# A change to a kernel

A Trainium2 kernel in raw Bass. Each change is traced through the code before it is run; then its result is given, and at the end why.

## The inputs

From the reference program:

~~~python
D_MODEL = 1024
BATCH = 1
SEQ = 512
DEPTH = 1
DEC_BATCH = 8
DEC_SEQ = 1
PAST_LEN = 1024
PAGE_SIZE = 128
MIX_WIDTH = D_MODEL
MLA_WIDTH = D_MODEL // 2
POOL_WIDTH = MIX_WIDTH - MLA_WIDTH
MLA_HEADS = 4
V_HEAD = MLA_WIDTH // MLA_HEADS
QK_NOPE = 128
QK_ROPE = 64
Q_LORA = 384
KV_LORA = 256
MLA_SCALE = (QK_NOPE + QK_ROPE) ** -0.5
Q_BLOCK = 128
POOL_WINDOWS = (2, 4, 8, 16)
POOL_GROUPS = len(POOL_WINDOWS)
POOL_GROUP_W = POOL_WIDTH // POOL_GROUPS
POOL_STATE = max(POOL_WINDOWS) - 1
N_MEM = 256
MEM_HEADS = 4
MEM_HEAD_DIM = D_MODEL // MEM_HEADS
MEM_SCALE = MEM_HEAD_DIM ** -0.5
D_FF = -(-8 * D_MODEL // (3 * 256)) * 256
IN_WIDTH = Q_LORA + KV_LORA + QK_ROPE + POOL_WIDTH
ROPE_THETA = 10000.0
EPS = 1e-6
kernel_name = "hymba_mla_pool_memxattn_step"
~~~

The reference program's inputs, by name, type and shape:

~~~text
x_prompt: float32 [1, 512, 1024]
x_sample: float32 [8, 1, 1024]
mem_prompt: float32 [1, 256, 1024]
cache_kv_latent: float32 [1, 80, 128, 256]
cache_k_rope: float32 [1, 80, 128, 64]
cache_pool: float32 [1, 8, 15, 512]
cache_mem_k: float32 [1, 8, 256, 4, 256]
cache_mem_v: float32 [1, 8, 256, 4, 256]
page_table: int32 [8, 8]
norm_mix: float32 [1, 1024]
w_in: float32 [1, 1024, 1216]
q_norm: float32 [1, 384]
w_uq: float32 [1, 384, 768]
kv_norm: float32 [1, 256]
w_uk: float32 [1, 256, 4, 128]
w_uv: float32 [1, 256, 4, 128]
w_pool: float32 [1, 4, 128, 128]
pool_scale: float32 [1, 512]
w_out: float32 [1, 1024, 1024]
norm_x: float32 [1, 1024]
mem_norm: float32 [1, 1024]
w_xq: float32 [1, 1024, 1024]
w_mk: float32 [1, 1024, 1024]
w_mv: float32 [1, 1024, 1024]
w_xo: float32 [1, 1024, 1024]
norm_ffn: float32 [1, 1024]
w_gate: float32 [1, 1024, 2816]
w_up: float32 [1, 1024, 2816]
w_down: float32 [1, 2816, 1024]
norm_final: float32 [1024]
~~~

## The kernel

This version passes the check below. Parts that the changes do not touch are left out, as marked.

~~~python
from contextlib import ExitStack
import numpy as np
import concourse.bass as bass
from concourse import mybir
F32 = mybir.dt.float32
F32R = mybir.dt.float32r
I32 = mybir.dt.int32
U32 = mybir.dt.uint32
ALU = mybir.AluOpType
ACT = mybir.ActivationFunctionType
AX = mybir.AxisListType.X
P = 128
D = 1024
KD = D // P
TP = 512
NB = 8
T = TP + NB
TH = T // 2
HALF = [(0, TH), (TH, T)]
PROMPT = [(0, TH), (TH, TP)]
# ... lines 21 to 30 left out
FF = 2816
NF = FF // P
WINDOWS = (2, 4, 8, 16)
NST = 15
EPS = 1e-6
# ... lines 36 to 56 left out
S_XQ = S_OUT + KD
MEM_TILES = ([("mm", j) for j in range(4)] + [("mv", 0, i) for i in (0, 1)] + [("mm", 4), ("mm", 5)] +
             [("mv", 1, i) for i in (0, 1)] + [("mm", 6), ("mm", 7)] + [("mv", h, i) for h in (2, 3) for i in (0, 1)])
S_MEM = S_XQ + KD
S_XO = S_MEM + len(MEM_TILES)
S_FFN = S_XO + KD
# ... lines 63 to 68 stand in the diff
           [[(0, 7), (1, 7)], [(2, 7)]], [[(3, 0), (3, 1)], [(3, 2), (3, 3)]],
           [[(3, 4), (3, 5)], [(3, 6), (3, 7)]]]
QBUF = 4
K_SLOT, V_SLOT = [0, 1, 2, 3, 5, 4, 6, 7], [2, 7, 4, 6, 8, 9, 2, 7]
ADDED = {1: 0, 2: 1, 3: 2, 6: 3}
class Order:
# ... lines 75 to 81 left out
def bank_order():
    o = [("gain",), ("xs",)] + [("xt", c) for c in range(5)]
    o += [("in", 0, f) for f in (0, 1)] + [("xt", 6), ("xt", 7), ("bc",)] + [("in", 1, f) for f in (0, 1)]
    for m in range(2, 10):
# ... lines 86 to 90 left out
        if m == 4:
            o += [("ssq", "nkv")]
# ... lines 93 to 99 left out
    o += [("ssq", "nq")]
# ... lines 101 to 115 left out
    o += [("own",)]
# ... lines 117 to 131 left out
    for m in range(KD):
        o += [("xq", m, f) for f in (0, 1)]
        if m == 0:
            o += [("ssq", "nxs")]
        if m in (2, 4, 6):
            o += [("qt", m // 2 - 1)]
        if m == 6:
            o += [("ssq", "nx")]
# ... lines 140 to 142 left out
    o += mem_scores(2) + [("mn", 2)] + turned(1) + mem_scores(3) + [("mn", 3), ("mv", 2)] + mixed(1)
    o += turned(2) + [("mv", 3)] + mixed(2) + turned(3) + [("xo", 0, 0), ("cot",)] + mixed(3)
    o += [("xo", m, f) for m in range(KD) for f in (0, 1) if m or f]
    for j in range(NF):
        o += [("g", j, 0), ("g", j, 1)]
# ... lines 148 to 158 stand in the diff
    o += [("ms", "n1"), ("n1d",), ("bc",)]
    o += [("ckv", r, f) for r in (0, 1) for f in (0, 1)]
    o += [("krx", f) for f in (0, 1)] + [("gT2",), ("cpT",)]
    o += [("up", g, f) for g in (3, 2) for f in (0, 1)]
    o += [("kr", f) for f in (0, 1)]
    o += [("ms", "nkv"), ("nkd",)]
# ... lines 165 to 167 left out
    o += [("ms", "nq"), ("rq",)]
# ... lines 169 to 181 left out
    for n, m in enumerate(OUT_ORDER):
        o += [("xo1", m, f) for f in (0, 1) if f or m >= NFIRST]
        if n == MT_AT - 3:
            o += [("ms", "mem")]
        if n == MT_AT - 2:
            o += [("memn",)]
    o += [("ms", "nxs"), ("rx",), ("ms", "nx"), ("rxp",), ("cnegm", 0), ("cmx",), ("cdiag",), ("cpn", 0), ("cdif",), ("csum",)]
    o += [("cnegm", 1), ("cpn", 1), ("cpnorm",), ("cnegm", 2), ("cnegm", 3), ("cpn", 2), ("cpn", 3)]
    o += [("xo2", m, f) for m in range(KD) for f in (0, 1)]
# ... lines 191 to 201 stand in the diff
    o += [("kr", f) for f in (0, 1)]
    o += [("c", r) for r in (0, 1)]
    o += [("pm", 3), ("pm", 2), ("pm", 1)] + [("cq", 0, f) for f in (0, 1)]
    o += [("pm", 0)] + [("cq", m, f) for m in (1, 2) for f in (0, 1)]
    o += [("py", g, f) for g in (3, 2, 1, 0) for f in (0, 1)]
# ... lines 207 to 220 left out
    o += [("mm", 6), ("mm", 7)] + pair("cpt", 1) + [("mv", 2)] + pair("cpv", 1) + pair("cpt", 2) + [("mv", 3)]
    o += pair("cpv", 2) + pair("cpt", 3) + [("cot",)] + pair("cpv", 3)
    o += [("xo2", m, f) for m in range(KD) for f in (0, 1)]
    o += [("h", j, f) for j in range(NF) for f in (0, 1)]
    return o
# ... lines 226 to 232 stand in the diff
BY_LOW = ("ot", "py", "pt", "uvs", "mt", "xq", "mv", "cpt", "cpv", "cot")
BY_VALUE = {
    "ssq": lambda norm, *f: ("ms", norm) + f,
    "gain": lambda: ("gT",), "gain2": lambda: ("gT2",), "xs": lambda: ("xs1",), "bc": lambda: ("bc",), "bk": lambda: ("c", 1, 0), "cp": lambda: ("cpT",),
    "in": in_value, "qls": lambda: ("qls",),
    "o": lambda m, f: ("xo1", m, f), "xo": lambda m, f: ("xo2", m, f),
    "g": lambda j, f: ("gv", j, f), "d": lambda m, f: ("xo3", m, f),
    "y": lambda t, k: ("y", t, k),
}
def build(nc, a, consts, outs):
# ... lines 243 to 246 left out
    with ctx:
# ... lines 248 to 259 left out
        xT = keep("xT", [KD, T])
# ... lines 261 to 263 left out
        ident = keep("ident", [P])
# ... lines 265 to 277 left out
        sq = keep("sq", [TH])
        o_tmp = where["at"]
        tmp = keep("tmp", [4, TH])
# ... lines 281 to 294 left out
        n1 = n1_all[:, 0:5]
# ... lines 296 to 328 left out
        x_nat = at("x_nat", [5, D], F32, o_ring)
# ... lines 330 to 350 left out
        x_sq = at("x_sq", [4, D], F32, a0 + KD * RB)
        x_sq2 = at("x_sq2", [D], F32, a0 + 4 * RB)
# ... lines 353 to 375 left out
        S = at("S", [TPP, SQ], F32, o_s)
# ... lines 377 to 390 left out
        m_nat = at("m_nat", [2, D], F32, g0)
        m_sq = at("m_sq", [2, D], F32, g0 + 8192)
# ... lines 393 to 397 left out
        kv_slot = [at(f"kv_slot{i}", [2, D], F32, o) for i, o in enumerate(kv_at)]
# ... lines 399 to 425 left out
        h_hi = keep("h_hi", [NF, T], F32R)
        h_lo = keep("h_lo", [NF, T], F32R)
# ... lines 428 to 431 left out
        x_rows = at("x_rows", [5, D], F32, b0)
        g_row = at("g_row", [D], F32, b0 + 5 * D * 4)
        y_ss = at("y_ss", [5, 3], F32, o_tmp)
        y_rstd = at("y_rstd", [5], F32, o_tmp + 64)
        y_first = at("y_first", [1], F32, o_tmp + 128)
        squared = at("squared", [4, 512], F32, b0 + 6 * D * 4)
        ps = ctx.enter_context(nc.psum_tensor("ps", [P, 8, 512], F32))
# ... lines 439 to 447 left out
        val = sem("val")
        hi, lo = sem("hi"), sem("lo")
        rest_hi, rest_left, rest_lo = sem("rest_hi"), sem("rest_left"), sem("rest_lo")
        root = sem("root")
# ... lines 452 to 499 left out
        y_sq = sem("y_sq")
        y_act = sem("y_act")
# ... lines 502 to 509 left out
        def full(eng, key):
            n = BANK[key]
            eng.wait_ge(bank_full[n % RING], n // RING + 1)
            return ps[:, n % RING]
# ... lines 514 to 541 left out
        def columns(w, c0, k0=0, k1=KD, n=P):
# ... lines 543 to 547 left out
        for c0 in in_cols:
# ... lines 549 to 585 left out
        def used(eng, s):
            if s >= S_DOWN:
                m, part = divmod(s - S_DOWN, 3)
                if part == 2:
                    full(eng, ("d", m, 1))
                else:
                    eng.wait_ge(down_used, 2 * m + part + 1)
# ... lines 593 to 617 left out
        def w(s, k, c0=0, n=P):
            o = k * slots[s][1] + c0
            return whi[:, s % SPL, o:o + n], wlo[:, s % SPL, o:o + n]
# ... lines 621 to 629 left out
        def rows_of(t):
            return P if t < 4 else NB
        def store_y(eng, t):
            n = rows_of(t)
            dst = y_p[0, t * P:(t + 1) * P, :] if t < 4 else y_s.rearrange("b t d -> (b t) d")
            eng.dma_start(dst, x_rows[0:n, t, :]).then_inc(y_st, 16)
        block = ctx.enter_context(nc.Block())
        @block.sync
        def _(sp):
# ... lines 639 to 645 left out
            sp.dma_start(ident[:, :], consts[:, 0:P]).then_inc(ident_in, 16)
# ... lines 647 to 662 left out
            for i in range(NPG):
                rows = slice(i * P // NPG, (i + 1) * P // NPG)
                sp.dma_start(page_ids[rows, :], a["page_table"][:, i:i + 1].rearrange("b o -> o b")
                             .to_broadcast([P // NPG, NB]), allow_slow_non_contiguous=True).then_inc(ids_in, 16)
# ... lines 667 to 704 left out
            for s in range(S_XO + 2, NSLOT):
                load_w(s)
                if s == S_DOWN + 6:
                    full(sp, ("u", NF - 1, 1))
                    sp.dma_start(g_row[:, :], a["norm_final"].rearrange("(o d) -> o d", o=1).to_broadcast([P, D])).then_inc(g_row_in, 16)
            for t in range(0, 5, 2):
                sp.wait_ge(val, VAL["yout", t] + 1)
# ... lines 712 to 717 left out
        def _(gp):
            steps, done = [0], [0]
            def step(ins):
                steps[0] += 1
                ins.then_inc(gp_step, 1)
                gp.wait_ge(gp_step, steps[0])
# ... lines 724 to 760 left out
            gp.tensor_scalar(row_ids[:, :], page_ids[:, :], float(PAGE // TPP), row_in_page[:, 0:1],
                             ALU.mult, ALU.add).then_inc(rows_known, 1)
            gp.wait_ge(rows_known, 1)
            for n, g in enumerate((3, 2, 1, 0)):
# ... lines 765 to 785 left out
                gp.tensor_tensor(made[:, win - 1:TP], made[:, win - 1:TP], ws[:, win - 1:TP], ALU.add).then_inc(pm_made, 1)
# ... lines 787 to 807 left out
            for n, (h, i) in enumerate(units()):
# ... lines 809 to 818 left out
                gp.tensor_scalar(inv_diag[i][:, :], ident[:, :], stat[:, 3, i:i + 1], 0.0, ALU.mult, ALU.add).then_inc(inv_placed, 1)
# ... lines 820 to 827 left out
            for t in (0, 1):
                gp.tensor_scalar(m_diag[:, t, :], ident[:, :], mem_ss[:, 2 + t:3 + t], 0.0, ALU.mult, ALU.add).then_inc(mem_placed, 1)
            gp.wait_ge(val, VAL["xo1", OUT_ORDER[-1], 1] + 1)
            squares("nx", "xo1", range(KD), lambda c: xT[:, c, :], accx, sqx)
            for g, halves in enumerate(SPREADS):
# ... lines 833 to 835 left out
                for i, members in enumerate(halves):
# ... lines 837 to 843 left out
                    gp.dma_start(q_by[n % QBUF][:, 0:len(members), :], rows.rearrange("h b d -> (h b) d").unsqueeze(0)
                                 .to_broadcast([P, len(members), MD])).then_inc(q_in[n % QBUF], 16)
            squares("nf", "xo2", range(KD), lambda c: xT[:, c, :])
        @block.scalar
        def _(act):
# ... lines 849 to 861 left out
            def after(key):
                act.wait_ge(val, VAL[key] + 1)
# ... lines 864 to 873 left out
            def roots(norm, t):
                after(("ms", norm) if norm in ("nkv", "mem", "nq", "nxs", "nx") else ("ms", norm, 1))
                act.activation(t, t, ACT.Sqrt).then_inc(root, 1)
# ... lines 877 to 882 left out
            def row_square(t):
                for i in (0, 1):
                    act.wait_ge(x_in[i], 16)
                act.activation(x_sq[:, min(t, 2), :], x_nat[:, t, :], ACT.Square, accum_out=n1[:, t:t + 1]).then_inc(x_squared, 1)
            act.wait_ge(n1_set, 1)
            act.activation(y_first[0:1, :], n1_all[0:1, 6:7], ACT.Sqrt).then_inc(root_ready, 1)
# ... lines 889 to 909 left out
            act.activation(x_sq[0:NB, 3, :], x_nat[0:NB, 4, :], ACT.Square, accum_out=n1[0:NB, 4:5]).then_inc(x_squared, 1)
            after(("ms", "n1"))
            act.activation(n1, n1, ACT.Sqrt).then_inc(root, 1)
            def turned_weights():
# ... lines 914 to 916 left out
                act.activation(copies[:, :, :, :], ident[:, :].rearrange("p (k x) -> p k x", x=SQ).unsqueeze(2)
                               .to_broadcast([P, P // SQ, P // SQ, SQ]), ACT.Copy).then_inc(copies_made, 1)
                act.activation(ident_r[:, :], ident[:, :], ACT.Copy).then_inc(mask_made, 1)
                act.activation(mask_r[:, :], mask[:, :], ACT.Copy, scale=1e-8).then_inc(mask_made, 1)
                act.activation(minus_r[:, :], ident[:, :], ACT.Copy, scale=-1.0).then_inc(mask_made, 1)
# ... lines 922 to 940 left out
            def query_high(h, f):
                c0, c1 = PROMPT[f]
                b = full(act, ("un", h, f))
                if f:
                    act.activation(qs[:, h, :], b[:, TH - NB:TH], ACT.Copy).then_inc(qs_raw, 1)
# ... lines 946 to 1105 left out
            for n, m in enumerate(OUT_ORDER):
# ... lines 1107 to 1111 left out
                for f, (c0, c1) in enumerate(HALF):
                    after(("xo1", m, f))
                    high(("xo1", m, f), B_hi[:, m, c0:c1], xT[:, m, c0:c1], gain(G_X + m))
                if n == MT_AT - 3:
                    roots("mem", mem_ss[:, 2:4])
# ... lines 1117 to 1121 left out
            for m in range(KD):
                split_w(S_XQ + m + 2)
                if m == 0:
                    roots("nxs", rx[:, 4:5])
# ... lines 1126 to 1129 left out
                if m == 6:
                    roots("nx", rx[:, 0:4])
# ... lines 1132 to 1140 left out
            def split_next(key):
                split_w(S_MEM + MEM_TILES.index(key) + 2)
# ... lines 1143 to 1236 left out
            for m in range(KD):
                split_w(S_XO + m + 2)
                for f, (c0, c1) in enumerate(HALF):
                    after(("xo2", m, f))
                    high(("xo2", m, f), B_hi[:, m, c0:c1], xT[:, m, c0:c1], gain(G_FFN + m))
            for j in range(NF):
                split_w(S_FFN + 2 * j + 2)
                split_w(S_FFN + 2 * j + 3)
                if j == 0:
                    roots("nf", rstd[:, :])
                for f, (c0, c1) in enumerate(HALF):
                    after(("gv", j, f))
                    act.activation(sig[:, f, :], gate[:, f, :], ACT.Sigmoid).then_inc(sig_set, 1)
                for f, (c0, c1) in enumerate(HALF):
                    after(("h", j, f))
                    high(("h", j, f), h_hi[:, j, c0:c1], hv[:, f, :])
            def row_squares(t, k, x):
                n, made = rows_of(t), 5 * k + t
                if made >= 4:
                    act.wait_ge(y_sq, made - 3)
                act.activation(squared[0:n, made % 4, 0:x.shape[1]], x[0:n], ACT.Square, accum_out=y_ss[0:n, t, k:k + 1]).then_inc(y_sq, 1)
            for m in range(KD):
                for part in range(3):
                    split_w(S_DOWN + 3 * m + part + 2)
                if m == 4:
                    act.activation(y_first[0:1, :], ones[0:1, 0:1], ACT.Sqrt).then_inc(root_ready, 1)
                if m == 5:
                    for t in range(5):
# ... lines 1265 to 1278 stand in the diff
        def _(dve):
            steps, splits, vals = [0], [0], [0]
            def step(ins):
                steps[0] += 1
                ins.then_inc(dve_step, 1)
                dve.wait_ge(dve_step, steps[0])
            def value(key, ins):
                assert VAL[key] == vals[0], key
                vals[0] += 1
                ins.then_inc(val, 1)
            def own(key):
                dve.wait_ge(val, VAL[key] + 1)
# ... lines 1291 to 1309 left out
            def inverse_rms(norm, width, dst):
                for f, (c0, c1) in enumerate(HALF):
                    b = full(dve, ("ssq", norm, f))
                    value(("ms", norm, f), dve.tensor_scalar(dst[:, c0:c1], b[:, 0:TH], 1.0 / width, EPS, ALU.mult, ALU.add))
                dve.wait_ge(root, ROOTS.index(norm) + 1)
                step(dve.reciprocal(dst[:, :], dst[:, :]))
            def add_residual(key, out_key, m, f):
                c0, c1 = HALF[f]
                b = full(dve, key)
                settle()
                ins = dve.tensor_tensor(xT[:, m, c0:c1], b[:, 0:TH], xT[:, m, c0:c1], ALU.add)
                value(out_key, ins)
            def scaled(key, dst, r, f, out_key):
                c0, c1 = HALF[f]
                b = full(dve, key)
                settle()
                ins = dve.tensor_tensor(dst, b[:, 0:TH], r[:, c0:c1], ALU.mult)
                value(out_key, ins)
            step(dve.memset(qrs[:, :, :], 0.0))
            dve.memset(n1_all, 1.0).then_inc(n1_set, 1)
            dve.wait_ge(ident_in, 16)
            dve.tensor_reduce(fold[:, :], ident[:, :].rearrange("p (g x) -> p x g", x=SQ), AX, ALU.add).then_inc(fold_set, 1)
            value(("gT",), dve.tensor_copy(gT[:, 0:KD], full(dve, ("gain",))[:, 0:KD]))
            b = full(dve, ("xs",))[:, 0:KD * NB].rearrange("p (c n) -> p c n", c=KD)
            own(("gT",))
            value(("xsg",), dve.tensor_tensor(xsg, b, gT[:, G_MIX:G_MIX + KD].unsqueeze(2).to_broadcast([P, KD, NB]), ALU.mult))
            value(("xs1",), dve.tensor_copy(xT[:, :, TP:T], b))
            low(("xs1",), B_lo[:, :, TP:T], xsg, B_hi[:, :, TP:T])
            def copy_x(c):
                value(("x1", c), dve.tensor_copy(xT[:, c, 0:TP], full(dve, ("xt", c))))
            def low_x(c):
                low(("x1", c), B_lo[:, c, 0:TP], xT[:, c, 0:TP], B_hi[:, c, 0:TP], gain(G_MIX + c))
# ... lines 1342 to 1358 left out
            dve.tensor_tensor_reduce(x_sq2[:, :], x_nat[:, 2, :], x_nat[:, 2, :], 1.0, 0.0, ALU.mult, ALU.add,
                                     n1[:, 2:3]).then_inc(x_squared, 1)
            dve.wait_ge(x_squared, 5)
            value(("ms", "n1"), dve.tensor_scalar(n1, n1, 1.0 / D, EPS, ALU.mult, ALU.add))
            dve.wait_ge(root, ROOTS.index("n1") + 1)
            step(dve.reciprocal(n1, n1))
            for t in range(4):
                dve.tensor_scalar(n1_diag[:, t, :], ident[:, :], n1[:, t:t + 1], None, ALU.mult)
            value(("n1d",), dve.tensor_scalar(n1_diag_s[0:NB, :], ident[0:NB, 0:NB], n1[0:NB, 4:5], None, ALU.mult))
            def rope(x, dst, rot_key, f, out_key):
                c0, c1 = HALF[f]
# ... lines 1370 to 1372 left out
                frees(dve.tensor_tensor(tmp[:, 1, :], b[:, 0:TH], rope_s[:, c0:c1], ALU.mult), rot_key)
                freed(dve, rot_key)
                value(out_key, dve.tensor_tensor(dst[:, c0:c1], tmp[:, 0, :], tmp[:, 1, :], ALU.add))
            def evicted(m):
                key = IN_TILES[m]
                for f, (c0, c1) in enumerate(HALF):
                    if key[0] == "cq":
                        dst = cq[:, key[1], c0:c1]
                    elif key[0] == "ckv":
                        dst = cT[:, key[1], c0:c1]
                    elif key[0] == "krx":
# ... lines 1384 to 1391 left out
            def gained(m):
                for f, (c0, c1) in enumerate(HALF):
# ... lines 1394 to 1396 left out
            for m in range(10):
# ... lines 1398 to 1405 left out
                if m == 3:
                    for g in range(4):
                        win = WINDOWS[g]
                        old = cp_T[:, g, :].rearrange("p (b t) -> p b t", b=NB)[:, :, NST - win + 1:NST]
                        dve.tensor_reduce(ps_[:, g, :], old, AX, ALU.add).then_inc(old_set, 1)
                if m == 4:
# ... lines 1412 to 1419 left out
                    b = full(dve, ("ssq", "nkv"))
                    dve.tensor_scalar(n1[0:NB, 4:5], b[0:NB, 4:5], 1.0 / KVL, EPS, ALU.mult, ALU.add).then_inc(n1_set, 1)
                    dve.wait_ge(n1_set, 2)
                    value(("ms", "nkv"), dve.tensor_scalar(n1[:, 0:4], b[:, 0:4], 1.0 / KVL, EPS, ALU.mult, ALU.add))
                    dve.wait_ge(root, ROOTS.index("nkv") + 1)
                    step(dve.reciprocal(n1, n1))
                    settle()
                    for t in range(4):
                        dve.tensor_scalar(n1_diag[:, t, :], ident[:, :], n1[:, t:t + 1], None, ALU.mult)
                    value(("nkd",), dve.tensor_scalar(n1_diag_s[0:NB, :], ident[0:NB, 0:NB], n1[0:NB, 4:5], None, ALU.mult))
# ... lines 1430 to 1454 left out
            value(("ms", "nq"), dve.tensor_scalar(rq[:, :], full(dve, ("ssq", "nq"))[:, 0:4 + NB], 1.0 / QL, EPS, ALU.mult, ALU.add))
            split_w(S_UQ + 2)
            dve.wait_ge(root, ROOTS.index("nq") + 1)
# ... lines 1458 to 1604 left out
            for n, m in enumerate(OUT_ORDER):
# ... lines 1606 to 1616 left out
                    value(("ms", "mem"), dve.tensor_scalar(mem_ss[:, 2:4], mem_ss[:, 0:2], 1.0 / D, EPS, ALU.mult, ALU.add))
                if n == MT_AT - 2:
                    dve.wait_ge(root, ROOTS.index("mem") + 1)
# ... lines 1620 to 1627 left out
            def scores_of(g):
                for i, members in enumerate(SPREADS[g]):
                    slot_ = (2 * g + i) % QBUF
                    dve.wait_ge(q_in[slot_], 16 * ((2 * g + i) // QBUF + 1))
                    for n, (h, b) in enumerate(members):
                        keys = cached(dve, b)
                        for m2 in (0, 1):
                            ins = dve.tensor_tensor_reduce(
                                prod[:, :], keys[:, m2, h * MD:(h + 1) * MD], q_by[slot_][:, n, :],
                                1.0, 0.0, ALU.mult, ALU.add, Sc[:, b, m2, h:h + 1])
                            if (n, m2) != (len(members) - 1, 1):
                                step(ins)
# ... lines 1640 to 1642 left out
            step(dve.tensor_tensor(s_sq[:, :, :], xT[:, :, TP:T], xT[:, :, TP:T], ALU.mult))
            dve.tensor_reduce(s_acc[:, :], s_sq[:, :, :].rearrange("p c b -> p b c"), AX, ALU.add).then_inc(s_summed, 1)
            for m in range(KD):
                split_w(S_XQ + m + 2)
                if m == 0:
                    b = full(dve, ("ssq", "nxs"))
                    step(dve.memset(rx[:, 4:5], 1.0))
                    value(("ms", "nxs"), dve.tensor_scalar(rx[0:NB, 4:5], b[0:NB, 0:1], 1.0 / D, EPS, ALU.mult, ALU.add))
                    dve.wait_ge(root, ROOTS.index("nxs") + 1)
                    value(("rx",), dve.reciprocal(rx[:, 4:5], rx[:, 4:5]))
                for f, (c0, c1) in enumerate(PROMPT):
                    b = full(dve, ("xq", m, f))
                    dve.wait_ge(hi, SPLIT["xq", m, f] + 1)
                    if f:
                        dve.tensor_copy(qcs[:, m, :], b[:, TH - NB:TH]).then_inc(qcs_set, 1)
                    low(("xq", m, f), q_lo[:, m, c0:c1], b[:, 0:c1 - c0], q_hi[:, m, c0:c1])
                if m == 6:
                    b = full(dve, ("ssq", "nx"))
                    value(("ms", "nx"), dve.tensor_scalar(rx[:, 0:4], b[:, 0:4], 1.0 / D, EPS, ALU.mult, ALU.add))
                    dve.wait_ge(root, ROOTS.index("nx") + 1)
                    step(dve.reciprocal(rx[:, 0:4], rx[:, 0:4]))
# ... lines 1664 to 1667 left out
            def split_next(key):
                split_w(S_MEM + MEM_TILES.index(key) + 2)
# ... lines 1670 to 1677 left out
            def cmaxes(h):
                if h == 0:
                    dve.wait_ge(rx_made, 1)
                    own(("rxp",))
                for ip in (0, 1):
                    b = full(dve, ("cs", h, ip)).rearrange("p (i m) -> p i m", i=2)
                    step(dve.reduce_max(cstat[:, 0, h % 2, 2 * ip:2 * ip + 2], b, AX))
                value(("cnegm", h), dve.tensor_tensor(cstat[:, 1, h % 2, :], cstat[:, 0, h % 2, :], x_scale[:, 1], ALU.mult))
            def normalised(h):
                for ip in (0, 1):
                    freed(dve, ("cs", h, ip))
                step(dve.reciprocal(cstat[:, 3, h % 2, :], cstat[:, 2, h % 2, :]))
                p4 = Pc[:, h % 2].rearrange("p a b m -> p (a b) m")
                value(("cpn", h), dve.tensor_tensor(p4, p4, cstat[:, 3, h % 2, :].unsqueeze(2).to_broadcast([P, 4, NMEM]), ALU.mult))
# ... lines 1692 to 1703 left out
            value(("cmx",), dve.tensor_reduce(cols[:, 3], Sc[:, :, :, :].rearrange("p b j h -> p b h j"), AX, ALU.max))
# ... lines 1705 to 1707 left out
            frees(dve.reduce_max(top, b[0:NB * NH, 0:P], AX), ("cmxt",))
            freed(dve, ("cmxt",))
            value(("cdiag",), dve.tensor_scalar(diag[0:NB * NH, :], ident[0:NB * NH, 0:NB * NH], top, None, ALU.mult))
# ... lines 1711 to 1719 left out
            value(("csum",), dve.tensor_reduce(cols[:, 6], Pcs[:, :, :, :].rearrange("p b j h -> p b h j"), AX, ALU.add))
# ... lines 1721 to 1725 left out
            ins = dve.reciprocal(cols[:, 7].rearrange("p b h -> p (b h)"), full(dve, ("ctot",))[:, 0:NB * NH])
# ... lines 1727 to 1747 left out
            for m in range(KD):
                split_w(S_XO + m + 2)
                def cross_low(f):
                    c0, c1 = HALF[f]
                    low(("xo2", m, f), B_lo[:, m, c0:c1], xT[:, m, c0:c1], B_hi[:, m, c0:c1], gain(G_FFN + m))
                for f in (0, 1):
                    add_residual(("xo", m, f), ("xo2", m, f), m, f)
# ... lines 1755 to 1759 left out
            for j in range(NF):
                split_w(S_FFN + 2 * j + 2)
                split_w(S_FFN + 2 * j + 3)
                if j == 0:
                    inverse_rms("nf", D, rstd)
                for f in (0, 1):
                    scaled(("g", j, f), gate[:, f, :], rstd, f, ("gv", j, f))
                for f, (c0, c1) in enumerate(HALF):
                    b = full(dve, ("u", j, f))
                    settle()
                    ins = dve.tensor_tensor(upv[:, f, :], b[:, 0:TH], rstd[:, c0:c1], ALU.mult)
                    frees(ins, ("u", j, f))
                    freed(dve, ("u", j, f))
                    step(dve.tensor_tensor(upv[:, f, :], upv[:, f, :], gate[:, f, :], ALU.mult))
                    dve.wait_ge(sig_set, 2 * j + f + 1)
                    value(("h", j, f), dve.tensor_tensor(hv[:, f, :], upv[:, f, :], sig[:, f, :], ALU.mult))
                for f, (c0, c1) in enumerate(HALF):
                    low(("h", j, f), h_lo[:, j, c0:c1], hv[:, f, :], h_hi[:, j, c0:c1])
            def gained_rows(t, k, width):
                n = rows_of(t)
                b = full(dve, ("y", t, k))
                dve.wait_ge(y_sq, 5 * k + t + 1)
                ins = dve.tensor_tensor(x_rows[0:n, t, 512 * k:512 * k + width], b[0:n, 0:width], g_row[0:n, 512 * k:512 * k + width], ALU.mult)
                value(("y", t, k), ins)
            dve.memset(y_ss[:, :, :], 1.0)
            for m in range(KD):
                for part in range(3):
                    split_w(S_DOWN + 3 * m + part + 2)
                if m == KD - 1:
# ... lines 1789 to 1813 stand in the diff
            uses, order = [0], bank_order()
            def out(key):
                n = BANK[key]
                assert n == uses[0], key
                uses[0] += 1
                if n >= RING:
                    freed(pe, order[n - RING])
                return ps[:, n % RING]
            def filled(ins, key):
                ins.then_inc(bank_full[BANK[key] % RING], 1)
            def after(key):
                pe.wait_ge(val, VAL[key] + 1)
            def split(key):
                pe.wait_ge(lo, SPLIT[key] + 1)
            def weights(s):
                pe.wait_ge(w_lo, 2 * (s + 1))
            def mm3(dst, left, right, first, last):
                pe.matmul(dst, left[0], right[0], start=first, stop=False)
                pe.matmul(dst, left[0], right[1], start=False, stop=False)
                return pe.matmul(dst, left[1], right[0], start=False, stop=last)
            def tile(key, s, rights, c0=0, n=TH, last_low=None):
                b = out(key)
                for k, right in enumerate(rights):
                    if last_low and k == len(rights) - 1:
                        split(last_low)
                    ins = mm3(b[:, 0:n], w(s, k, c0), right, k == 0, k == len(rights) - 1)
                filled(ins, key)
                return ins
            def sum_squares(norm, order):
                for f, (c0, c1) in enumerate(HALF):
                    pe.wait_ge(sums, 2 * order + f + 1)
                    key = ("ssq", norm, f)
                    filled(pe.matmul(out(key)[:, 0:TH], ones[:, :], acc[:, c0:c1], start=True, stop=True), key)
# ... lines 1847 to 1849 left out
            def turn_x(t, c):
                return pe.transpose(xt[c][:, t * P:(t + 1) * P], x_nat[:, t, c * P:(c + 1) * P], ident[:, :])
            pe.wait_ge(mix_in, 16)
            filled(pe.transpose(b_gain[:, 0:KD], gains[0:KD, :], ident[0:KD, 0:KD]), ("gain",))
            pe.wait_ge(xs_in, 16)
            for c in range(KD):
                ins = pe.transpose(b_xs[:, c * NB:(c + 1) * NB], x_nat[0:NB, 4, c * P:(c + 1) * P], ident[0:NB, 0:NB])
# ... lines 1857 to 1867 left out
            def in_chunk(m, k):
                split(("x1", k))
                for f, (c0, c1) in enumerate(HALF):
                    ins = mm3(in_bank[m][f][:, 0:TH], w(S_IN + m, k), (B_hi[:, k, c0:c1], B_lo[:, k, c0:c1]), k == 0, k == KD - 1)
# ... lines 1872 to 1875 left out
            weights(S_IN)
# ... lines 1877 to 1887 left out
            weights(S_IN + 1)
# ... lines 1889 to 1899 left out
            for m in range(2, 10):
                weights(S_IN + m)
                for f, (c0, c1) in enumerate(HALF):
                    ins = tile(("in", m, f), S_IN + m, [(B_hi[:, k, c0:c1], B_lo[:, k, c0:c1]) for k in range(KD)])
                if m == 2:
                    pe.wait_ge(gains_in, 16 * 7)
                    filled(pe.transpose(out(("gain2",))[:, 0:NG], gains[0:NG, :], ident[0:NG, 0:NG]), ("gain2",))
# ... lines 1907 to 1909 left out
                    for g in range(4):
                        ins = pe.transpose(b[:, g * n:(g + 1) * n], cp_nat[0:n, g * P:(g + 1) * P], ident[0:n, 0:n])
                    filled(ins, ("cp",))
                    pe.wait_ge(wuk_in, 16)
                    for h in range(NH):
                        b = out(("wuk", h))
                        for k in (0, 1):
                            ins = pe.transpose(b[:, k * P:(k + 1) * P], wuk_raw[:, k, h * P:(h + 1) * P], ident[:, :])
                        filled(ins, ("wuk", h))
                if m == 3:
                    for f, (c0, c1) in enumerate(HALF):
                        after(("krx", f))
                        filled(pe.matmul(out(("rotk", f))[:, 0:TH], perm[:, :], krx[:, c0:c1], start=True, stop=True), ("rotk", f))
                if m == 4:
                    b = out(("ssq", "nkv"))
# ... lines 1925 to 1927 left out
                    filled(pe.matmul(b[0:NB, 4:5], acc[:, TP:T], ones[:, 0:1], start=True, stop=True), ("ssq", "nkv"))
# ... lines 1929 to 1934 left out
                if m == 8:
                    after(("c", 1, 0))
                    for t in range(4):
                        b = out(("ct", t))
                        for r in (0, 1):
                            ins = pe.transpose(b[:, r * P:(r + 1) * P], cT[:, r, t * P:(t + 1) * P], ident[:, :])
                        filled(ins, ("ct", t))
                    b = out(("kt",))
                    for t in range(4):
                        ins = pe.transpose(b[:, t * RP:(t + 1) * RP], kr[0:RP, t * P:(t + 1) * P], ident[0:RP, 0:RP])
                    filled(ins, ("kt",))
                    b = out(("smp",))
                    for r in (0, 1):
                        pe.transpose(b[0:NB, r * P:(r + 1) * P], cT[:, r, TP:T], ident[:, :])
                    filled(pe.transpose(b[0:NB, KVL:KVL + RP], kr[0:RP, TP:T], ident[0:RP, 0:RP]), ("smp",))
            after(("up", 0, 1))
            b = out(("us",))
            for g in range(4):
                ins = pe.transpose(b[0:NB, g * P:(g + 1) * P], up[:, g, NST + TP:NST + T], ident[:, :])
            filled(ins, ("us",))
            b = out(("ut",))
            for g in range(4):
                ins = pe.transpose(b[0:NST, g * P:(g + 1) * P], up[:, g, TP:NST + TP], ident[:, :])
# ... lines 1958 to 1969 left out
            weights(S_UK)
            split(("c", 1))
            pe.wait_ge(mask_made, 3)
            for h in range(NH):
                b = out(("kn", h))
                held["kn", h] = b
                for r in (0, 1):
                    ins = mm3(b, w(S_UK, r, h * P), (cT_hi[:, r, :], cT_lo[:, r, :]), r == 0, r == 1)
# ... lines 1978 to 2197 left out
            def query_rows(h):
                b = out(("qt", h))
                pe.wait_ge(qcs_set, 2 * h + 2)
                for i in (0, 1):
                    ins = pe.transpose(b[0:NB, i * P:(i + 1) * P], qcs[:, 2 * h + i, :], ident[:, :])
                filled(ins, ("qt", h))
            for m in range(KD):
                weights(S_XQ + m)
                for f, (c0, c1) in enumerate(HALF):
# ... lines 2207 to 2209 left out
                if m == 0:
                    b = out(("ssq", "nxs"))
                    pe.wait_ge(s_summed, 1)
                    filled(pe.matmul(b[0:NB, 0:1], s_acc[:, :], ones[:, 0:1], start=True, stop=True), ("ssq", "nxs"))
                if m in (2, 4, 6):
                    query_rows(m // 2 - 1)
                if m == 6:
                    b = out(("ssq", "nx"))
# ... lines 2218 to 2220 left out
                    filled(ins, ("ssq", "nx"))
            def key_tile(j):
                s = S_MEM + MEM_TILES.index(("mm", j))
                weights(s)
                tile(("mm", j), s, [(mT_hi[:, k, :], mT_lo[:, k, :]) for k in range(KD)], n=NMEM)
            def key_rows(h):
                b = out(("mn", h))
                for i in (0, 1):
                    freed(pe, ("mm", 2 * h + i))
                    for t in (0, 1):
                        ins = pe.transpose(b[:, (2 * t + i) * P:(2 * t + i + 1) * P],
                                           kv_T[:, (2 * h + i) % 4, t * P:(t + 1) * P], ident[:, :])
                filled(ins, ("mn", h))
            def value_tile(h):
                b = out(("mv", h))
                for i in (0, 1):
                    s = S_MEM + MEM_TILES.index(("mv", h, i))
                    weights(s)
# ... lines 2239 to 2250 left out
            def mem_scores(h):
                split(("mm", 2 * h + 1))
                for ip in (0, 1):
                    b = out(("cs", h, ip))
                    for i in (0, 1):
                        q = slice((2 * ip + i) * P, (2 * ip + i + 1) * P)
                        for dc in (0, 1):
                            c = 2 * h + dc
                            ins = mm3(b[:, i * NMEM:(i + 1) * NMEM], (q_hi[:, c, q], q_lo[:, c, q]),
                                      (mk_hi[:, h % 2, dc, :], mk_lo[:, h % 2, dc, :]), dc == 0, dc == 1)
                    filled(ins, ("cs", h, ip))
            def turned(h):
                after(("cpn", h))
                for mb in (0, 1):
                    b = out(("cpt", h, mb))
                    for i in range(4):
                        ins = pe.transpose(b[:, i * P:(i + 1) * P], Pc[:, h % 2, i // 2, i % 2, mb * P:(mb + 1) * P], ident[:, :])
                    filled(ins, ("cpt", h, mb))
            def mixed(h):
                split(("cpt", h, 1))
                split(("mv", h))
                for dc in (0, 1):
                    b = out(("cpv", h, dc))
                    for mb in (0, 1):
                        c = slice(dc * P, (dc + 1) * P)
                        ins = mm3(b, (mv_hi[:, h % 2, mb, c], mv_lo[:, h % 2, mb, c]),
# ... lines 2277 to 2299 left out
            filled(pe.transpose(b[0:NB * NH, 0:P], cols[:, 3].rearrange("p b h -> p (b h)"), ident[:, :]), ("cmxt",))
# ... lines 2301 to 2334 left out
            weights(S_XO)
            b0_ = out(("xo", 0, 0))
            def first_cross(k0, k1):
                for k in range(k0, k1):
                    ins = mm3(b0_[:, 0:TH], w(S_XO, k), (A_hi[:, k, 0:TH], A_lo[:, k, 0:TH]), k == 0, k == KD - 1)
# ... lines 2340 to 2343 left out
            for d in (0, 1):
                ins = pe.transpose(b[:, d * P:(d + 1) * P], co_nat[:, d * P:(d + 1) * P], ident[:, :])
# ... lines 2346 to 2349 left out
            for m in range(KD):
                weights(S_XO + m)
                for f, (c0, c1) in enumerate(HALF):
                    if m or f:
                        tile(("xo", m, f), S_XO + m, A(c0, c1))
            for j in range(NF):
                for i, key in enumerate(("g", "u")):
                    s = S_FFN + 2 * j + i
                    weights(s)
                    for f, (c0, c1) in enumerate(HALF):
# ... lines 2360 to 2362 left out
                        ins = tile((key, j, f), s, B(c0, c1), last_low=("xo2", KD - 1, f) if first else None)
                    if first:
                        sum_squares("nf", 3)
            def turn_rows(key, t, chunks):
                n, c = rows_of(t), t * P
                b = out(key)
# ... lines 2369 to 2375 stand in the diff
                    weights(s)
                    for f, (c0, c1) in enumerate(HALF):
                        if m == 0 and part == 2:
                            split(("h", NF - 1, f))
                        elif m == 0:
                            split(("h", k1 - 1, f))
                        for k in range(k0, k1):
                            ins = mm3(b[f][:, 0:TH], w(s, k - k0), (h_hi[:, k, c0:c1], h_lo[:, k, c0:c1]), k == 0, k == NF - 1)
                        if part == 2:
# ... lines 2385 to 2405 stand in the diff
        "pool_scale", "w_out", "norm_x", "mem_norm", "w_xq", "w_mk", "w_mv", "w_xo", "norm_ffn", "w_gate", "w_up",
        "w_down", "norm_final"]
_OUTS = [(1, TP, D), (NB, 1, D), (1, 1, TP, KVL), (1, 1, TP, RP), (1, 1, NST, PW), (1, 1, NMEM, NH, MD),
         (1, 1, NMEM, NH, MD), (1, NB, 1, KVL), (1, NB, 1, RP), (1, NB, NST, PW)]
def constants():
# ... lines 2411 to 2445 left out
~~~

## The check

Each version is built for the chip and then run in the instruction-level simulator with its race detector on. The run must end, and the outputs must be finite and agree with the reference within bounds. A version can fail by a data race, a semaphore race, a deadlock, NaN or inf, wrong values, a read of memory that it has not written, or a refusal by the build. The simulator fills memory that was never written with NaN and refuses most reads of bytes that still belong to an earlier tile.

## Change 1, to the kernel above

~~~diff
--- before.py
+++ after.py
@@ -63,6 +63,7 @@
 S_DOWN = S_FFN + 2 * NF
 DPART = [(0, 8), (8, 16), (16, 22)]
 NSLOT = S_DOWN + 3 * KD
+Y_GROUP = [(0, 1), (2, 3, 4)]
 SPREADS = [[[(0, 0), (0, 1)], [(0, 2)]], [[(0, 3), (0, 4)], [(0, 5), (0, 6)]],
            [[(1, 0), (1, 1)], [(1, 2)]], [[(1, 3), (1, 4)], [(1, 5), (1, 6)]],
            [[(2, 0), (2, 1)], [(2, 2)]], [[(2, 3), (2, 4)], [(2, 5), (2, 6)]],
@@ -148,11 +149,11 @@
         if j == 0:
             o += [("ssq", "nf", f) for f in (0, 1)]
         o += [("u", j, 0), ("u", j, 1)]
-    for m in range(KD):
+    for m in range(KD - 1):
         o += [("d", m, f) for f in (0, 1)]
         if m == 5:
             o += [("y", t, 0) for t in range(5)]
-    o += [("y", t, 1) for t in range(5)] + [("z", 0), ("z", 1)]
+    o += [("d", KD - 1, 0)] + [("y", t, 1) for t in range(5)] + [("d", KD - 1, 1), ("z", 0), ("z", 1)]
     return o
 def val_order():
     o = [("gT",), ("xsg",), ("xs1",)] + [("x1", c) for c in range(0, KD, 2)]
@@ -191,11 +192,13 @@
     o += [("ms", "nf", f) for f in (0, 1)]
     for j in range(NF):
         o += [("gv", j, 0), ("gv", j, 1), ("h", j, 0), ("h", j, 1)]
-    for m in range(KD):
+    for m in range(KD - 1):
         o += [("xo3", m, f) for f in (0, 1)]
         if m in (5, 6):
             o += [("y", t, m - 5) for t in range(5)]
-    o += [("ms", "nz"), ("z", 0), ("z", 1), ("yinv",)] + [("yout", t) for t in (0, 2, 4)]
+    for g in (0, 1):
+        o += [("xo3", KD - 1, g), ("z", g)] + [("zs",)] * g + [("ms", "nz", g), ("yinv", g)]
+        o += [("yout", t) for t in Y_GROUP[g] if t % 2 == 0]
     return o
 def split_order():
     o = [("xs1",)] + [("x1", c) for c in range(KD)]
@@ -226,7 +229,7 @@
 def rest_order():
     return ([("kn", h) for h in range(NH)] + [("un", h, f) for h in range(NH) for f in (0, 1)] +
             [("v", t) for t in range(4)])
-ROOTS = ["n1", "nkv", "nq", "mem", "nxs", "nx", "nf", "nz"]
+ROOTS = ["n1", "nkv", "nq", "mem", "nxs", "nx", "nf", "nz0", "nz1"]
 def in_value(m, f):
     return IN_TILES[m] + (f,)
 BY_REST = ("kn", "un", "v")
@@ -1265,14 +1268,16 @@
                         row_squares(t, 0, full(act, ("y", t, 0)))
             for t in range(5):
                 row_squares(t, 1, full(act, ("y", t, 1))[:, 0:3 * P])
-            for t in range(5):
-                row_squares(t, 2, full(act, ("z", t // 4))[:, t % 4 * P:(t % 4 + 1) * P])
-            after(("ms", "nz"))
-            act.activation(y_rstd[:, :], y_rstd[:, :], ACT.Sqrt).then_inc(root, 1)
-            after(("yinv",))
-            for t in (1, 3):
+            for g, ts in enumerate(Y_GROUP):
+                for i, t in enumerate(ts):
+                    row_squares(t, 2, full(act, ("z", g))[:, i * P:(i + 1) * P])
+                after(("ms", "nz", g))
+                r = y_rstd[:, ts[0]:ts[-1] + 1]
+                act.activation(r, r, ACT.Sqrt).then_inc(root, 1)
+                after(("yinv", g))
+                t = 2 * g + 1
                 act.activation(x_rows[:, t, :], x_rows[:, t, :], ACT.Copy, scale=y_rstd[:, t:t + 1]).then_inc(y_act, 1)
-                act.wait_ge(y_act, t // 2 + 1)
+                act.wait_ge(y_act, g + 1)
                 store_y(act, t)
             assert splits[0] == len(SPLIT.at)
         @block.vector
@@ -1789,25 +1794,30 @@
                     for t in range(5):
                         gained_rows(t, 1, 3 * P)
                 for f in (0, 1):
-                    add_residual(("d", m, f), ("xo3", m, f), m, f)
+                    if m < KD - 1:
+                        add_residual(("d", m, f), ("xo3", m, f), m, f)
                 if m == 5:
                     dve.wait_ge(g_row_in, 16)
                     for t in range(5):
                         gained_rows(t, 0, 4 * P)
-            dve.wait_ge(y_sq, 15)
-            step(dve.tensor_reduce(y_rstd[:, :], y_ss[:, :, :], AX, ALU.add))
-            value(("ms", "nz"), dve.tensor_scalar(y_rstd[:, :], y_rstd[:, :], 1.0 / D, EPS, ALU.mult, ALU.add))
-            b = full(dve, ("z", 0))
-            value(("z", 0), dve.tensor_tensor(x_rows[:, 0:4, 7 * P:D], b[:, 0:4 * P].rearrange("p (t c) -> p t c", t=4),
-                                              g_row[:, 7 * P:D].unsqueeze(1).to_broadcast([P, 4, P]), ALU.mult))
-            b = full(dve, ("z", 1))
-            value(("z", 1), dve.tensor_tensor(x_rows[0:NB, 4, 7 * P:D], b[0:NB, 0:P], g_row[0:NB, 7 * P:D], ALU.mult))
-            dve.wait_ge(root, ROOTS.index("nz") + 1)
-            value(("yinv",), dve.reciprocal(y_rstd[:, :], y_rstd[:, :]))
-            own(("yinv",))
-            for t in (0, 2, 4):
-                n = rows_of(t)
-                value(("yout", t), dve.tensor_scalar(x_rows[0:n, t, :], x_rows[0:n, t, :], y_rstd[0:n, t:t + 1], None, ALU.mult))
+            for g, ts in enumerate(Y_GROUP):
+                add_residual(("d", KD - 1, g), ("xo3", KD - 1, g), KD - 1, g)
+                b = full(dve, ("z", g))
+                value(("z", g), dve.tensor_tensor(x_rows[:, 2 * g:2 * g + 2, 7 * P:D], b[:, 0:2 * P].rearrange("p (t c) -> p t c", t=2),
+                                                  g_row[:, 7 * P:D].unsqueeze(1).to_broadcast([P, 2, P]), ALU.mult))
+                if g:
+                    value(("zs",), dve.tensor_tensor(x_rows[0:NB, 4, 7 * P:D], b[0:NB, 2 * P:3 * P], g_row[0:NB, 7 * P:D], ALU.mult))
+                dve.wait_ge(y_sq, 10 + ts[-1] + 1)
+                r = y_rstd[:, ts[0]:ts[-1] + 1]
+                step(dve.tensor_reduce(r, y_ss[:, ts[0]:ts[-1] + 1, :], AX, ALU.add))
+                value(("ms", "nz", g), dve.tensor_scalar(r, r, 1.0 / D, EPS, ALU.mult, ALU.add))
+                dve.wait_ge(root, ROOTS.index(f"nz{g}") + 1)
+                value(("yinv", g), dve.reciprocal(r, r))
+                own(("yinv", g))
+                for t in ts:
+                    if t % 2 == 0:
+                        n = rows_of(t)
+                        value(("yout", t), dve.tensor_scalar(x_rows[0:n, t, :], x_rows[0:n, t, :], y_rstd[0:n, t:t + 1], None, ALU.mult))
             assert splits[0] == len(SPLIT.at) and vals[0] == len(VAL.at)
         @block.tensor
         def _(pe):
@@ -2369,7 +2379,13 @@
                 for i, m in enumerate(chunks):
                     ins = pe.transpose(b[0:n, i * P:(i + 1) * P], xT[:, m, c:c + n], ident[:, :])
                 filled(ins, key)
-            for m in range(KD):
+            def turn_last(g):
+                b = out(("z", g))
+                for i, t in enumerate(Y_GROUP[g]):
+                    n, c = rows_of(t), t * P
+                    ins = pe.transpose(b[0:n, i * P:(i + 1) * P], xT[:, KD - 1, c:c + n], ident[:, :])
+                filled(ins, ("z", g))
+            for m in range(KD - 1):
                 b = [out(("d", m, f)) for f in (0, 1)]
                 for part, (k0, k1) in enumerate(DPART):
                     s = S_DOWN + 3 * m + part
@@ -2385,21 +2401,29 @@
                             filled(ins, ("d", m, f))
                     if part < 2:
                         ins.then_inc(down_used, 1)
-                    if (m, part) == (KD - 1, 1):
-                        after(("xo3", KD - 2, 1))
-                        for t in range(5):
-                            turn_rows(("y", t, 1), t, range(4, 7))
                 if m == 5:
                     after(("xo3", 3, 1))
                     for t in range(5):
                         turn_rows(("y", t, 0), t, range(4))
+            for f, (c0, c1) in enumerate(HALF):
+                b = out(("d", KD - 1, f))
+                for part, (k0, k1) in enumerate(DPART):
+                    s = S_DOWN + 3 * (KD - 1) + part
+                    if f == 0:
+                        weights(s)
+                    for k in range(k0, k1):
+                        ins = mm3(b[:, 0:TH], w(s, k - k0), (h_hi[:, k, c0:c1], h_lo[:, k, c0:c1]), k == 0, k == NF - 1)
+                    if part == 2:
+                        filled(ins, ("d", KD - 1, f))
+                    elif f == 0 and part == 1:
+                        after(("xo3", KD - 2, 1))
+                        for t in range(5):
+                            turn_rows(("y", t, 1), t, range(4, 7))
+                    elif f == 1 and part == 0:
+                        after(("xo3", KD - 1, 0))
+                        turn_last(0)
             after(("xo3", KD - 1, 1))
-            b = out(("z", 0))
-            for t in range(4):
-                ins = pe.transpose(b[:, t * P:(t + 1) * P], xT[:, KD - 1, t * P:(t + 1) * P], ident[:, :])
-            filled(ins, ("z", 0))
-            b = out(("z", 1))
-            filled(pe.transpose(b[0:NB, 0:P], xT[:, KD - 1, TP:T], ident[:, :]), ("z", 1))
+            turn_last(1)
             assert uses[0] == len(BANK.at)
 _INS = ["x_prompt", "x_sample", "mem_prompt", "cache_kv_latent", "cache_k_rope", "cache_pool", "cache_mem_k",
         "cache_mem_v", "page_table", "norm_mix", "w_in", "q_norm", "w_uq", "kv_norm", "w_uk", "w_uv", "w_pool",
~~~

### Trace

1. The hunks in order.
   - `Y_GROUP = [(0, 1), (2, 3, 4)]` is new.
   - `bank_order` ends d6, then `("d",7,0)`, five `("y",t,1)`, `("d",7,1)`, `("z",0)`, `("z",1)`.
   - `val_order` gets, per group, `xo3 7 g`, `z g`, `zs` for g = 1, `ms nz g`, `yinv g` and the even `yout`.
   - `ROOTS` gets `nz0`, `nz1` in place of `nz`.
   - ScalarE: squares of z, root and odd-row scaling per group (`y_sq`, `root`, `y_act`).
   - VectorE: residual 7, z gain, sum, inverse and even rows per group (`x_rows`, `y_ss`, `y_rstd`).
   - TensorE: `turn_last(g)` is new. The m = 7 tile runs half by half, without `down_used`.

2. Do the TensorE bank uses follow `bank_order`? For f = 0: `out(("d",7,0))`, parts 0 and 1, then `after(("xo3", KD - 2, 1))` and five `turn_rows`, then part 2 and `filled`. For f = 1: `out(("d",7,1))`, part 0, `turn_last(0)` takes z0, parts 1 and 2, then z1. The sequence d70, y0..y4, d71, z0, z1 equals the list. Each `mm3` chain has start at k = 0 and stop at k = 21, and the transposes between go to other ring entries, so no chain's bits are cleared. Closed by `assert n == uses[0], key`.

3. Is each transpose reading finished columns? `TH` = 260. Group 0 reads columns 0 to 255 of chunk 7, inside half 0, after `after(("xo3", KD - 1, 0))`. Group 1 reads 256 to 383, 384 to 511 and 512 to 519, spanning both halves, after `after(("xo3", KD - 1, 1))`. Half 1's residual writes columns 260 and up, clear of group 0's transposes. The z1 bank gets 384 columns; t = 4 fills only partitions 0 to 7 of the last 128, and both readers use only those: `x[0:n]` with n = 8, and `b[0:NB, 2 * P:3 * P]`. No unwritten read.

4. Are the value numbers right? VectorE at m = 7 does five `("y",t,1)`, skips the residuals, then g = 0: xo3 7 0, z0, ms nz0, yinv0, yout0. For g = 1: xo3 7 1, z1, zs, ms nz1, yinv1, yout2, yout4. `[("zs",)] * g` adds one entry at g = 1 only. All agree with the list. Sync waits on yout 0, 2, 4, which all exist.

5. Can the halves deadlock each other? VectorE in g = 0 waits for d70, then z0. z0 needs only xo3 7 0, which was issued earlier, and d71's first eight k chunks. ScalarE squares z0 after its five k = 1 squares, which need `turn_rows` only. `ms nz0` then meets a root: `ROOTS.index("nz0") + 1` is 8, the eighth increment. `nz1` is 9. ScalarE waits for yinv0, stores row tile 1, then takes z1. No cycle.

6. The removed increments: `used` waits for `2 * m + part + 1` on `down_used`, so m = 7 parts 0 and 1 would need 15 and 16. The main loop now supplies 14. Who waits for 15? The last split is `split_w(S_DOWN + 3 * m + part + 2)` at s = S_DOWN + 23. If it reuses the slot of s − 3 = S_DOWN + 20, that is m = 6 part 2 and waits for `full(("d",6,1))`. All three weight parts of m = 7 then stay resident for the second half. If two slots existed, s − 2 = S_DOWN + 21 would want 15 and hang. The value of `SPL` and the body of `split_w` are left out, so this stays a conditional risk. Splitting two ahead of the part in use suits three slots.

7. `y_sq` counts: k = 2 squares have made = 10 to 14. g = 0 waits for 10 + 1 + 1 = 12, covering t = 0, 1. g = 1 waits for 15. The reduction reads `y_ss[:, 0:2, :]`, all written by count 12. `squared` slots reuse after `made - 3`. y_ss rows above NB of t = 4 are 1.0 from the memset. Closed.

8. `y_rstd`: VectorE writes columns 0:2, ScalarE takes the root after `ms nz0`, VectorE inverts after root 8. `own(("yinv", g))` precedes the even rows, and also covers the earlier `z` writes of `x_rows`, since `val` counts one engine's increments. ScalarE scales tile 1 at g = 0 and tile 3 at g = 1 after `yinv`. `act.wait_ge(y_act, g + 1)` precedes the store. The concurrent z1 gain writes tiles 2, 3, 4 while ScalarE handles tile 1. Disjoint.

9. Who reads bank z0, and when? The old VectorE code had `dve.wait_ge(y_sq, 15)` before `b = full(dve, ("z", 0))`, so all ScalarE squares had left the z banks. The new code has `b = full(dve, ("z", g))` and the z gain first; `dve.wait_ge(y_sq, 10 + ts[-1] + 1)` stands after them. ScalarE's `row_squares(t, 2, full(act, ("z", g))[...])` waits only for the same `bank_full` and for old `y_sq` counts. For t = 0, made = 10, it waits for y_sq 7, which ScalarE itself already produced.

10. Is there any other order between the two? ScalarE waits for no `val` between its k = 1 squares and its z0 squares; `after(("ms", "nz", 0))` comes later. VectorE passed `gained_rows(4, 1)`, hence y_sq 10, before residual 7, so ScalarE has its earlier squares done and is idle at z0. Both engines are released by the one `filled(ins, ("z", 0))`. ScalarE reads partitions 0 to 127, columns 0 to 255 in two instructions; VectorE reads the same partitions and 256 columns in one. Same bank, all four quadrants, same time. z1 repeats it with three squares against the gain and `zs`.

11. Are two reads harmless? The Trainium skill's page on PSUM says that ScalarE and VectorE on one bank and quadrant at once raise `PSUM_COLLISION`, read against read included, and that colliding reads mostly return wrong data. The passing code separates such readers elsewhere: `gained_rows` has `dve.wait_ge(y_sq, 5 * k + t + 1)` before its read of `b`, and the `xq` path waits for `hi` before even the `qcs` copy, which needs no high part. The suspicion stays open as a bank conflict.

12. Weighing. Bank order, value order, root counts, column halves and `y_ss` counts all close. The unordered ScalarE and VectorE reads of bank z0 come on every schedule, with nothing between them, and are met first. The dropped `down_used` increments matter only if a hidden slot count is two. What remains uncertain is whether the check counts a read against a read as a conflict; as finite arithmetic the result would be right. The forecast is a PSUM bank conflict between the z squares and the z gain.

Verdict before the run: it fails with a data race (chance of passing: 40 in 100).

### Result

The version failed with a data race.

~~~text
PsumBankConflict: PSUM bank conflict (core 0): Activation READ(ps) and the earlier DVE READ(ps) both use PSUM bank 2, partitions 0-31, and nothing orders them: the earlier instruction is DVE instruction #1059 and engine Activation is only synchronized with DVE instructions through #1058.
Prior Instruction I-4985 : DVE TensorTensor wait:S[bank_full2]>=50 out=[dt.float32@x_rows_216_set+896:[[5120, 128], [1024, 2], [1, 128]]] in=[dt.float32@ps_set+1024:[[4096, 128], [1, 256]], dt.float32@g_row_217_set+896:[[1024, 128], [0, 2], [1, 128]]] op=AluOpType.mult  update:S[val]++1
Current Instruction I-2440 : ACT Activation wait:S[y_sq]>=7 out=[dt.float32@squared_221_set+1024:[[2048, 128], [1, 128]], dt.float32@y_ss_218_set+2:[[15, 128], [1, 1]]] in=[dt.float32@ps_set+1024:[[4096, 128], [1, 128]], 0, 1, 0] func=ActivationFunctionType.Square  update:S[y_sq]++1
~~~

## Trying a fix

Steps 9 and 10 found it: DVE #1059 is the z0 gain behind `bank_full2` 50, and the Activation read is the z0 square behind `y_sq` 7, both in bank 2. The existing `y_sq` wait belongs before the gain, in both groups.

~~~diff
--- before.py
+++ after.py
@@ -1804,9 +1804,9 @@
                 add_residual(("d", KD - 1, g), ("xo3", KD - 1, g), KD - 1, g)
                 b = full(dve, ("z", g))
+                dve.wait_ge(y_sq, 10 + ts[-1] + 1)
                 value(("z", g), dve.tensor_tensor(x_rows[:, 2 * g:2 * g + 2, 7 * P:D], b[:, 0:2 * P].rearrange("p (t c) -> p t c", t=2),
                                                   g_row[:, 7 * P:D].unsqueeze(1).to_broadcast([P, 2, P]), ALU.mult))
                 if g:
                     value(("zs",), dve.tensor_tensor(x_rows[0:NB, 4, 7 * P:D], b[0:NB, 2 * P:3 * P], g_row[0:NB, 7 * P:D], ALU.mult))
-                dve.wait_ge(y_sq, 10 + ts[-1] + 1)
                 r = y_rstd[:, ts[0]:ts[-1] + 1]
                 step(dve.tensor_reduce(r, y_ss[:, ts[0]:ts[-1] + 1, :], AX, ALU.add))
~~~

VectorE now reads z0 only after `y_sq` 12 and z1 only after 15, when ScalarE has finished squaring that bank. Neither group's squares wait for a z value of that same group, so no cycle arises, and the reduction and `zs` stay covered. No count or space changes. The slot count behind the dropped `down_used` increments is still hidden, and a second fault may show there, though three slots look likely. Chance of passing: 88 in 100.

The patched version passed the check.

The run confirms that VectorE's z reads now stand in order after ScalarE's squares, and that the dropped `down_used` increments do not hang this program; it was not run on a chip. The patch cures the fault. It gives up only the overlap of the z gain with the same group's squares. Waits for ("z", 0) and ("zs",) ahead of the squares on ScalarE would be another place. No run tested group 1's wait alone.

## Why change 1 failed

The deciding rule is the Trainium skill's on its PSUM page, and the check holds to it: two engines on one bank and quadrant must be ordered, read against read included. The old VectorE code had `dve.wait_ge(y_sq, 15)` before it read either z bank, so every ScalarE square was complete. A chip would be harmed if the reads overlap in time: that page reports `PSUM_COLLISION` and mostly wrong data for colliding readers.

The trace in hindsight. Steps 9 and 10 decided it: the lost wait before the gain, and the common release of both engines.

Step 12 left open whether the check counts a read against a read; the message settles that it does. Step 6 rested on left-out lines, the slot count and `split_w`. The patched version keeps the same 14 increments of `down_used` and ran to its end, so the feared hang is absent. The z1 conflict of step 10 is likely in the failing version; the message does not name it, and the wait for 15, now before the group 1 gain, rules it out.

To carry over. When a change moves a VectorE read of a PSUM bank ahead of a semaphore wait, check whether that wait also kept it apart from ScalarE's read of the same bank, since two engines' reads of one bank and quadrant conflict as well when nothing orders them.
